# A change to a kernel

A Trainium2 kernel in raw Bass. Each change is traced through the code before it is run; then its result is given, and at the end why.

## The inputs

From the reference program:

~~~python
D_MODEL = 2048
BATCH = 1
SEQ = 256
DEPTH = 1
A_HEADS = 8
A_HEAD_DIM = 128
A_WIDTH = A_HEADS * A_HEAD_DIM
MOBA_BLOCK = 256
MOBA_TOPK = 3
MOBA_QBLOCK = 64
R_HEADS = 4
R_QK_DIM = 256
R_V_DIM = 512
R_QK_WIDTH = R_HEADS * R_QK_DIM
R_V_WIDTH = R_HEADS * R_V_DIM
R_CHUNK = 256
_FF_RAW = -(-8 * D_MODEL // 3)
D_FF = -(-_FF_RAW // 256) * 256
EPS = 1e-6
SEQ_ALIGN = 256
GLA_HEADS = 4
GLA_DK = 128
GLA_DV = 256
GLA_RANK = 16
GLA_TAU = 16.0
GLA_CHUNK = 64
DIFF_HEADS = 4
DIFF_DQK = 128
DIFF_DV = 2 * DIFF_DQK
Q_BLOCK = 128
D_FF_2 = 5632
CONV_W = 3
GLA_QK = GLA_HEADS * GLA_DK
GLA_V = GLA_HEADS * GLA_DV
DIFF_QK = DIFF_HEADS * 2 * DIFF_DQK
DIFF_V = DIFF_HEADS * DIFF_DV
MIX_WIDTH = GLA_V + DIFF_V
IN_SPLITS = (GLA_QK, GLA_QK, GLA_V, GLA_V, GLA_RANK, DIFF_QK, DIFF_QK, DIFF_V)
IN_COLS = sum(IN_SPLITS)
_drawn_inputs = setup_inputs
def setup_inputs(seed=0):
    out = dict(first_inputs(seed))
    for name, value in second_inputs(seed + 1).items():
        if name != "x":
            out[name + "_2"] = value
    return out
def setup_inputs(seed=0):
    import zlib
    import numpy as np
    out = dict(_drawn_inputs(seed))
    spreads = {}
    factors = {'q_norm': 8.0, 'k_norm': 8.0, 'b_alpha_2': 3.052, 'lambda_q1_2': 8.0, 'conv_b_2': 5.383}
    for name, (base, spread) in spreads.items():
        noise = np.random.default_rng([zlib.crc32(name.encode()), seed]).standard_normal(out[name].shape)
        drawn = base * np.exp(spread * noise) if base else spread * noise
        out[name] = __import__('jax').numpy.asarray(drawn.astype(out[name].dtype))
    for name, factor in factors.items():
        out[name] = (out[name] * factor).astype(out[name].dtype)
    return out
~~~

## The kernel

This version passes the check below. Parts that the changes do not touch are left out, as marked.

~~~python
from contextlib import ExitStack
import numpy as np
import concourse.bass as bass
from concourse import mybir
F32 = mybir.dt.float32
F32R = mybir.dt.float32r
ALU = mybir.AluOpType
ACT = mybir.ActivationFunctionType
AX = mybir.AxisListType
P = 128
SEQ = 256
NT = SEQ // P
DM = 2048
KT = DM // P
EPS = 1e-6
CHUNK = 1024
CPB = 8
SLOTS = 4
FF = 5632
FT = FF // P
FBLK = FF // 512
A_HEADS = 8
LATE = (0, 3, 4, 6)
TURNED_SCALE = (0, 3, 4, 6)
# ... lines 25 to 31 stand in the diff
A_SCALE = 128 ** -0.5
LAMBDA_INIT = 0.2
MASKED = 1e30
LEVELS = 7
# ... lines 36 to 38 left out
GAIN = {"mix": 0, "ffn": 16, "pre2": 32, "ffn2": 48, "q": 64, "k": 65, "lq1": 66, "lk1": 67, "lq2": 68, "lk2": 69}
GAIN_ROWS = 70
CONV_ROWS = 4 * FT
def shape_constants():
    i = np.arange(P)
    ident = np.eye(P)
# ... lines 45 to 69 left out
        self.eng, self.sem, self.base, self.k, self.at = eng, sem, 0, 0, None
# ... lines 71 to 79 left out
        self.base, self.k, self.at = self.base + self.k, 0, None
# ... lines 81 to 85 left out
        self.base, self.k, self.at = self.base + n * self.k, 0, None
def two_blocks(nc, a, out, c_first, c_decay, c_second):
    with ExitStack() as ctx:
# ... lines 89 to 91 left out
        def S(name):
            if name not in sems:
                sems[name] = ctx.enter_context(nc.semaphore(name))
            return sems[name]
# ... lines 96 to 98 left out
        hT = sb("hT", [P, KT, 2, SEQ], F32R)
# ... lines 100 to 102 left out
        resid = sb("resid", [P, NT, DM])
# ... lines 104 to 107 left out
        gains = sb("gains", [P, GAIN_ROWS])
        conv = sb("conv", [P, CONV_ROWS])
        small = sb("small", [P, 96])
        ident, ones = first[:, 0:P], first[:, P:2 * P]
# ... lines 112 to 116 left out
        rows_a = area[0].rearrange("p (t n) -> p t n", t=NT)
        tiles_b = area[1].rearrange("p (n t) -> p n t", t=SEQ)
        gv = area[1][:, 2048:].rearrange("p (t n) -> p t n", t=NT)
        rows_m = area[1].rearrange("p (t n) -> p t n", t=NT)
# ... lines 121 to 133 left out
        conv_in = temp[:, 0:4 * (2 + SEQ)].rearrange("p (f t) -> p f t", f=4)
# ... lines 135 to 141 left out
        ps = ctx.enter_context(nc.psum_tensor("ps", [P, 8, 512], F32))
        def halves(x):
            return x.rearrange("p (b a) -> p b a", b=2) if len(x.shape) == 2 else x.rearrange("p n (b a) -> p n b a", b=2)
        def in_turn(x):
            return x.rearrange("p (b a) -> p a b", b=2) if len(x.shape) == 2 else x.rearrange("p n (b a) -> p n a b", b=2)
        def halves_of(acc):
            return acc.rearrange("p (a b) -> p b a", b=2) if len(acc.shape) == 2 else acc.rearrange("p n (a b) -> p n b a", b=2)
        col = {}
# ... lines 150 to 153 left out
        sumsq = keep("sumsq", 2)
        rstd = keep("rstd", 2)
# ... lines 156 to 168 left out
        parts = keep("parts", 8)
# ... lines 170 to 177 left out
        eps = {n: keep(f"eps_{n}", 1) for n in ("head", "one", "gla", "diff")}
# ... lines 179 to 182 left out
        base, n_blocks = {}, 0
# ... lines 184 to 188 left out
        hi_ready, lo_ready, split_used = S("hi_ready"), S("lo_ready"), S("split_used")
        acc_freed = S("acc_freed")
# ... lines 191 to 196 left out
        gla_blocks = ("gg0", "gv1", "gg1")
        def gla_bank(h):
            return 4 if h < 3 else 0
        def gla_again(h):
# ... lines 201 to 206 stand in the diff
        block = ctx.enter_context(nc.Block())
        @block.sync
        def _(sp):
            def chunk_in(blk, c, src):
# ... lines 211 to 213 left out
                if len(src.shape) == 3:
                    dst = dst.rearrange("p (k n) -> p k n", k=2)[:, :, 0:src.shape[2]]
                sp.dma_start(dst, src).then_inc(loaded[c % SLOTS], 16)
# ... lines 217 to 225 left out
            def feed_in(name, w):
                with sp.Fori(0, FBLK) as i:
                    wide(base[name] + 2 * i, w, i * 512)
                    wide(base[name] + 2 * i + 1, w, FF + i * 512)
# ... lines 230 to 234 left out
            def x_piece(j):
                cs = slice(j * 2 * P, (j + 1) * 2 * P)
                if j >= 4:
                    sp.wait_ge(x_in[j % 4], 16)
                sp.dma_start(resid[:, :, cs], x_rows[:, :, cs]).then_inc(x_in[j % 4], 16)
# ... lines 240 to 276 left out
            for n, (q, t) in enumerate(((2, 0), (3, 0), (1, 1), (2, 1), (3, 1))):
                cs = slice(q * 512, q * 512 + 512)
                sp.wait_ge(S("y_ready"), n + 1)
                sp.dma_start(y_rows[:, t, cs], resid[:, t, cs]).then_inc(S("stored"), 16)
            sp.wait_ge(S("stored"), 16 * 8)
        @block.tensor
        def _(pe):
            def nothing(c):
                pass
            def acc_free(blk, all_of_them=False):
                if isinstance(blk, int) and blk == 0:
                    return
                pe.wait_ge(acc_freed, blk + 1 if all_of_them else blk)
            def chunk_ready(blk, c, turned, upto):
                if turned is not None:
                    pe.wait_ge(turned, upto)
                pe.wait_ge(lo_ready, blk * CPB + c + 1)
            def apart_chunk(c, par, turned):
                pe.wait_ge(turned, c + 1)
                for w, ready in ((whi, hi_ready), (wlo, lo_ready)):
                    pe.wait_ge(ready, c + 1)
                    for k2 in range(2):
                        kt = 2 * c + k2
                        for ft in range(4):
                            acc = ps[:, 4 * par + ft, :]
                            f = slice(k2 * 512 + ft * P, k2 * 512 + ft * P + P)
                            if w is whi:
                                mm = pe.matmul(acc, w[:, c, f], in_turn(hT[:, kt, :, :]), start=(kt == 0), stop=False)
# ... lines 305 to 311 stand in the diff
                for c in range(CPB):
                    if c < apart:
# ... lines 314 to 322 stand in the diff
                            if kt == 0 and bank_free is not None:
                                bank_free(ft)
                            pe.matmul(acc, whi[:, c % SLOTS, f], in_turn(hT[:, kt, :, :]), start=(kt == 0), stop=False)
                            mm = pe.matmul(acc[:, 0:SEQ], wlo[:, c % SLOTS, f], in_turn(hT[:, kt, 0, :]), start=False,
                                           stop=(kt == KT - 1))
                    mm.then_inc(split_used, 1)
                    side(c)
            def rows_mm(acc, x, t, c, f, start, stop):
                hi, lo = x[:, 0, t * P:t * P + P], x[:, 1, t * P:t * P + P]
                w_hi, w_lo = in_turn(whi[:, c % SLOTS, f]), in_turn(wlo[:, c % SLOTS, f])
                pe.matmul(acc, hi, w_hi, start=start, stop=False)
                pe.matmul(acc, hi, w_lo, start=False, stop=False)
                return pe.matmul(acc, lo, w_hi, start=False, stop=stop)
            def rows_block(blk, par, turned=None, side=nothing, whole=False, x=lambda kt: hT[:, kt, :, :]):
                acc_free(blk, whole)
                side(-1)
                for c in range(CPB):
                    chunk_ready(blk, c, turned, c + 1)
                    for k2 in range(2):
                        kt = 2 * c + k2
                        for t in range(NT):
                            mm = rows_mm(ps[:, 2 * par + t, :], x(kt), t, c,
# ... lines 345 to 351 stand in the diff
                for c in range(CPB if part is None else CPB - 2):
                    chunk_ready(blk, c, turned, turned0 + c // 2 + 1)
                    for hc in range(2):
                        if free is not None and c == 0:
                            free(hc)
                        for t in range(NT):
                            mm = rows_mm(ps[:, bank + 2 * hc + t, :], x(c), t, c,
                                         slice(hc * 512, hc * 512 + 512), c == 0, c == CPB - 1)
                    mm.then_inc(split_used, 1)
# ... lines 361 to 381 stand in the diff
                    with pe.Fori(start, n // 2) as i:
                        for par in range(2):
                            form(b + 2 * i + par, par, side=(lambda c: side(c, 2 * i + par)) if side else nothing)
            def turn_group(u, src, j, bank, rows, evicted=0):
                if u == 0:
                    pe.wait_ge(x_in[j % 4], 16 * (j // 4 + 1))
                else:
                    pe.wait_ge(S(f"{'norm_in' if u in LATE else 'rows'}{u}"), rows)
                if evicted:
                    pe.wait_ge(S(f"turned{u}"), evicted)
                for k2 in range(2):
                    for t in range(NT):
                        mm = pe.transpose(ps[:, bank, k2 * SEQ + t * P:k2 * SEQ + t * P + P],
                                          src[:, t, (2 * j + k2) * P:(2 * j + k2 + 1) * P], ident)
                mm.then_inc(S(f"turn{u}"), 1)
            def turn_ahead(u, src, done=0):
# ... lines 398 to 404 stand in the diff
                    if u in TURNED_SCALE and c == CPB - 1:
                        pe.wait_ge(S("scaled"), TURNED_SCALE.index(u) + 1)
                return side
# ... lines 408 to 410 left out
            def turn_gains(lo, hi, bank):
                pe.transpose(ps[:, bank, 0:hi - lo], g_rows[0:hi - lo, 3 if lo else 0, :],
                             ident[0:hi - lo, 0:hi - lo]).then_inc(S("gain_t"), 1)
            def first_side(c):
# ... lines 415 to 421 left out
                if c == CPB - 2:
                    pe.wait_ge(S("ones_in"), 16)
                    pe.wait_ge(S("diag"), 1)
                    pe.matmul(ps[:, 4, 0:SEQ], ones, scale_diag, start=True, stop=True).then_inc(S("scale"), 1)
# ... lines 426 to 655 left out
            def diff_attention(pos):
# ... lines 657 to 662 left out
                for h in at(pos, 7):
# ... lines 664 to 669 left out
                    mm.then_inc(S("d_turn"), 1)
                for h in at(pos, 3):
                    for c in range(2):
                        for t in range(NT):
                            mm = pe.matmul(ps[:, c, t * P:t * P + (t + 1) * P], tiles_a[:, 2 * h + c, t * P:t * P + P],
                                           tiles_a[:, 8 + 2 * h + c, 0:(t + 1) * P], start=True, stop=True)
                    mm.then_inc(S("d_score"), 1)
# ... lines 677 to 686 left out
            def last_gla(c):
                if c == 1:
                    pe.wait_ge(acc_freed, base["dv"] + 1)
# ... lines 690 to 693 left out
            def last_kept(n):
                def wait(hc):
                    if n == 0:
                        pe.wait_ge(S("turned5"), 4)
                        acc_free(base["o2"], hc == 1)
                        return
                    for kept in ("m_kept0", "m_kept1"):
                        pe.wait_ge(S(kept), 2 * n - 1 + hc)
                return wait
            for n in range(4):
# ... lines 704 to 721 stand in the diff
            own = Chain(act, S("act_own"))
            def nothing(k):
                pass
            def split(blk, c):
                act.wait_ge(loaded[c % SLOTS], 16 * (2 * blk + c // SLOTS + 1))
                if not (isinstance(blk, int) and blk * CPB + c < SLOTS):
                    act.wait_ge(split_used, blk * CPB + c - SLOTS + 1)
                act.activation(whi[:, c % SLOTS, :], raw[:, c % SLOTS, :], ACT.Copy).then_inc(hi_ready, 1)
# ... lines 730 to 739 left out
            def block_done(blk):
                act.wait_ge(split_used, (blk + 1) * CPB)
            def low_sums(blk, par, lo=lo_sum):
                block_done(blk)
                act.wait_ge(acc_freed, blk + 1)
# ... lines 745 to 747 left out
            def pairs(name, n, epilogue, side=None, first_side=None):
                b, start = base[name], 0
                if first_side is not None:
                    for par in range(2):
                        ahead(b + par, nothing if par else first_side)
                        epilogue(b + par, par, par)
                    start = 1
                if start < n // 2:
                    with act.Fori(start, n // 2) as i:
                        for par in range(2):
# ... lines 758 to 764 stand in the diff
                else:
                    for k2 in range(2):
                        ins = act.activation(dst[:, 2 * j + k2, 0, :], src[:, k2, :], ACT.Copy,
                                             scale=gains[:, col0 + 2 * j + k2:col0 + 2 * j + k2 + 1])
                ins.then_inc(S(f"turn_hi{u}"), 1)
            def turn_ahead(u, col0, done=0, todo=(), lead=3):
                def side(k):
                    for j in ((0, 1, 2) if k < 0 else (k + lead,)):
                        if done <= j < KT // 2:
# ... lines 774 to 780 stand in the diff
            def squares(u, src, q, width, ready):
                if u == 0:
                    for j in (2 * q, 2 * q + 1):
                        act.wait_ge(x_in[j % 4], 16 * (j // 4 + 1))
                else:
                    act.wait_ge(S(f"norm_in{u}"), ready)
                for t in range(NT):
                    ins = act.activation(rows_a[:, t, q * width:(q + 1) * width], src(t, q), ACT.Square,
                                         accum_out=parts[:, 4 * t + q:4 * t + q + 1])
                ins.then_inc(S("norm_part"), 1)
            def root(u):
                act.wait_ge(S("norm_sum"), NORMS.index(u) + 1)
                act.activation(sumsq, sumsq, ACT.Sqrt, bias=eps["one"], scale=1.0 / DM).then_inc(S("norm_sq"), 1)
            def root_ready():
                act.activation(warm, eps["one"], ACT.Sqrt)
            def resid_cols(t, q):
                return resid[:, t, q * 512:q * 512 + 512]
            act.sem_inc(S("gate1"), 1)
# ... lines 799 to 918 left out
            def feed_in(name, gate, first_side, stage_u):
                b = base[name]
                def pair(i, side):
                    ahead(b + 2 * i, side)
                    low_sums(b + 2 * i, 0)
                    ahead(b + 2 * i + 1, lambda k: gate(k, i))
                    low_sums(b + 2 * i + 1, 1)
                pair(0, first_side)
                pair(1, first_stage(stage_u))
                with act.Fori(2, FBLK) as i:
                    pair(i, nothing)
# ... lines 930 to 1028 left out
            def diff_attention(pos):
# ... lines 1030 to 1035 left out
                for h in at(pos, 7):
                    act.wait_ge(S("d_turn"), h + 1)
                    act.activation(dT[:, 0:SEQ], ps[:, 2, 0:SEQ], ACT.Copy)
                    act.activation(dT[:, SEQ + P:], ps[:, 2, SEQ + P:], ACT.Copy).then_inc(S("d_pT"), 1)
                for h in at(pos, 4):
                    act.wait_ge(S("d_top"), h + 1)
                    for t in range(NT):
                        for c in range(2):
                            kept = s_both[:, c, t * P:t * P + (t + 1) * P]
                            ins = act.activation(kept, kept, ACT.Exp, bias=negtop4[:, 2 * t + c:2 * t + c + 1], scale=A_SCALE,
                                                 accum_out=total4[:, 2 * t + c:2 * t + c + 1])
# ... lines 1047 to 1054 left out
                    norm_gla(G_HEADS - 2)
            ahead(base["dv"], last_gla)
            late_rows(dv, ACT.Copy)(base["dv"], 2, 0)
            ahead(base["dv"] + 1, diff_attention)
# ... lines 1059 to 1064 stand in the diff
            for n in range(4):
                blk = base["o2"] + n
                for k in range(CPB - 2):
                    if k < SLOTS:
                        split(blk, k + SLOTS)
                    else:
# ... lines 1071 to 1090 stand in the diff
                        diff_attention(8 * n + c + SLOTS + CPB)
            def gelu_gate(k, i):
                if k in (4, 5):
                    if k == 4:
# ... lines 1095 to 1101 left out
            def last_square(q, t):
                return act.activation(rows_d[:, t, q * 512:q * 512 + 512], ps[:, 2 * q + t, :], ACT.Square,
                                      accum_out=parts[:, 4 * t + q:4 * t + q + 1])
            def first_squares():
                act.wait_ge(split_used, (base["fo2"] + FBLK) * CPB - 4)
                for q in range(2):
                    for t in range(NT):
                        ins = last_square(q, t)
                    ins.then_inc(S("norm_part"), 1)
                root_ready()
            def last_sq(q, t):
                if q + t < 4:
                    act.wait_ge(S("fo2_part"), 2 * t + q - 1)
                else:
                    act.wait_ge(split_used, (base["fo2"] + FBLK) * CPB)
                last_square(q, t).then_inc(S("last_sq"), 1)
            def last_root(t):
                act.wait_ge(S("norm_sum"), NORMS.index(8) + 1 + t)
                act.activation(sumsq[:, t:t + 1], sumsq[:, t:t + 1], ACT.Sqrt, bias=eps["one"], scale=1.0 / DM).then_inc(S("norm_sq"), 1)
            def last_scaled(q, t):
                act.wait_ge(S("y_rstd"), t + 1)
                tile = rows_a[:, t, q * 512:q * 512 + 512]
                act.activation(tile, tile, ACT.Copy, scale=rstd[:, t:t + 1]).then_inc(S("y_scaled"), 1)
            def last_squares():
# ... lines 1126 to 1133 left out
                last_scaled(0, 1)
                for n, (q, t) in enumerate(POOL_TILES):
                    act.wait_ge(S("y_pool"), n + 1)
                    act.dma_start(y_rows[:, t, q * 512:q * 512 + 512], resid[:, t, q * 512:q * 512 + 512]).then_inc(S("stored"), 16)
# ... lines 1138 to 1145 stand in the diff
                else:
                    later(k)
            feed_in("ff2", gelu_gate, turn_ff2, 1)
            feed_out("fo2", 1, True, lambda k: first_squares() if k == SLOTS - 1 else None)
            last_squares()
        @block.vector
        def _(dve):
            own = Chain(dve, S("dve_own"))
            def nothing(k):
                pass
            def split(blk, c):
                dve.wait_ge(hi_ready, blk * CPB + c + 1)
                dve.tensor_tensor(wlo[:, c % SLOTS, :], raw[:, c % SLOTS, :], whi[:, c % SLOTS, :].bitcast(F32),
                                  ALU.subtract).then_inc(lo_ready, 1)
# ... lines 1160 to 1169 left out
            def block_done(blk):
                dve.wait_ge(split_used, (blk + 1) * CPB)
            def pairs(name, n, epilogue, side=None, first_side=None, per=0):
                b, start = base[name], 0
                if first_side is not None:
                    for par in range(2):
                        ahead(b + par, nothing if par else first_side)
                        epilogue(b + par, par, par)
                    start = 1
                if start < n // 2:
                    with dve.Fori(start, n // 2) as i:
                        own.begin(i - start, 2 * per)
                        for par in range(2):
                            ahead(b + 2 * i + par, (lambda k: side(k, 2 * i + par)) if side else nothing)
                            epilogue(b + 2 * i + par, par, 2 * i + par)
                    own.end(n // 2 - start)
            def add_low(blk, par, nth, dst, lo=lo_sum):
                dve.wait_ge(lo_copied, nth + 1)
# ... lines 1188 to 1194 stand in the diff
                else:
                    for k2 in range(2):
                        kt = 2 * j + k2
                        ins = dve.scalar_tensor_tensor(dst[:, kt, 1, :], src[:, k2, :], gains[:, col0 + kt:col0 + kt + 1],
                                                       dst[:, kt, 0, :].bitcast(F32), ALU.mult, ALU.subtract)
                ins.then_inc(S(f"turned{u}"), 1)
            def turn_ahead(u, col0, done=0, first=nothing, then=nothing, turn_before=(), lead=3):
                def side(k):
                    for j in ((0, 1, 2) if k < 0 else (k + lead,)):
                        if j not in turn_before:
                            first(j)
                        if done <= j < KT // 2:
                            turn_group(u, j, 4 + j % 4, hT, col0)
                        if j in turn_before:
                            first(j)
                        then(j)
                    if u in LATE:
                        late_scale(u, k)
                return side
            def late_scale(u, k):
# ... lines 1215 to 1219 left out
                if k == CPB - 3 and u in TURNED_SCALE:
                    dve.wait_ge(S("scale"), TURNED_SCALE.index(u) + 1)
                    own(dve.tensor_copy(scale_row, ps[:, 4, 0:SEQ]))
                    dve.sem_inc(S("scaled"), 1)
            def scaled(x):
                return dve.tensor_tensor(x, x, scale_row.rearrange("p (f t) -> p f t", f=1).to_broadcast([P, 4, SEQ]), ALU.mult)
            def row_scale(u, to=rstd, meanwhile=None):
                dve.wait_ge(S("norm_part"), 4 * NORMS.index(u) + 4)
                dve.tensor_reduce(sumsq, parts.rearrange("p (t q) -> p t q", q=4), AX.X, ALU.add).then_inc(S("norm_sum"), 1)
                if meanwhile is not None:
                    meanwhile()
                dve.wait_ge(S("norm_sq"), NORMS.index(u) + 1)
                own(dve.reciprocal(to, sumsq))
# ... lines 1233 to 1417 left out
            def feed_in(name, u, first_side, gate_sum, up_sum, per, side2, n_cols):
                b = base[name]
                def pair(i, side):
                    ahead(b + 2 * i, side)
                    gate_sum(b + 2 * i, i, n_cols + 2 * i)
                    ahead(b + 2 * i + 1, lambda k: side2(k, i))
                    up_sum(b + 2 * i + 1, i, n_cols + 2 * i + 1)
                pair(0, first_side)
                pair(1, lambda k: stage(u, 0, 0) if k == 4 else None)
                with dve.Fori(2, FBLK) as i:
                    own.begin(i - 2, per)
                    pair(i, nothing)
                own.end(FBLK - 2)
# ... lines 1431 to 1562 left out
            def diff_attention(pos):
# ... lines 1564 to 1576 left out
                for h in at(pos, 3):
                    dve.wait_ge(S("d_score"), h + 1)
                    for t in range(NT):
                        cs = slice(t * P, t * P + (t + 1) * P)
# ... lines 1581 to 1586 left out
                    dve.tensor_scalar(negtop4, top4, -A_SCALE, None, ALU.mult).then_inc(S("d_top"), 1)
                for h in at(pos, 5):
# ... lines 1589 to 1597 left out
                    for t in range(NT):
                        ins = dve.scalar_tensor_tensor(diff[:, kept[t]], s_both[:, 1, kept[t]], recip4[:, 2 * t + 1:2 * t + 2],
                                                       diff[:, kept[t]], ALU.mult, ALU.add)
# ... lines 1601 to 1603 left out
                if k == 4:
                    head_out(G_HEADS - 2)
            ahead(base["dv"], last_gla)
            ahead(base["dv"] + 1, diff_attention)
# ... lines 1608 to 1614 stand in the diff
                cs = slice(n % 2 * CHUNK + hc * 512, n % 2 * CHUNK + hc * 512 + 512)
                bank = 0 if n == 3 else 4
                if n >= 2:
                    m = halves(rows_m[:, :, cs])
# ... lines 1619 to 1624 stand in the diff
                    if k < SLOTS:
                        split(blk, k + SLOTS)
                    else:
                        split(blk + 1, k - SLOTS)
                    diff_attention(8 * n + k + CPB)
                    if n == 3 and k in (3, 4):
# ... lines 1631 to 1649 stand in the diff
                        dve.wait_ge(S("m_kept0"), 2 * n + 2)
                    else:
                        dve.wait_ge(S("norm_in7"), 2)
                    dve.sem_inc(acc_freed, 1)
# ... lines 1654 to 1672 stand in the diff
            def gain_next(j):
                if j in (2, 3):
                    m_gain(j)
            def conv_sum(blk, i, nth):
                own(add_low(blk, 0, nth, conv_in[:, :, 2:]))
                dve.sem_inc(acc_freed, 1)
                own(scaled(conv_in[:, :, 2:]))
            def convolve(tap, i):
# ... lines 1681 to 1684 left out
                for f in range(4):
                    src = conv_in[:, f, tap:tap + SEQ]
                    w = conv[:, bass.ds(tap * FT + 4 * i + f, 1)]
                    dst = gate_t[:, f * SEQ:f * SEQ + SEQ]
                    if tap == 0:
                        ins = dve.tensor_scalar(dst, src, w, None, ALU.mult)
                    else:
                        ins = dve.scalar_tensor_tensor(dst, src, w, dst, ALU.mult, ALU.add)
                if tap < 2:
                    own(ins)
                else:
                    ins.then_inc(S("conv_done"), 1)
            def up_ready(blk, i, nth):
# ... lines 1698 to 1704 stand in the diff
                return halves_of(ps[:, 2 * q + t, :])
            def out_gain(q, t):
                return dve.tensor_tensor(out_tile(q, t), halves_of(ps[:, 2 * q + t, :]),
                                         halves(area_g[:, q * 512:q * 512 + 512]), ALU.mult)
            def out_gains(k):
                if k == 4:
                    dve.wait_ge(S("post_in2"), 16)
                    for q in range(2):
                        dve.wait_ge(S("norm_part"), 4 * NORMS.index(8) + q + 1)
# ... lines 1714 to 1716 left out
            def out_rstd(t):
                dve.tensor_reduce(sumsq[:, t:t + 1], parts[:, 4 * t:4 * t + 4], AX.X, ALU.add).then_inc(S("norm_sum"), 1)
            def out_sum(q, t):
                cs = slice(q * 512, q * 512 + 512)
                r = halves(resid[:, t, cs])
                dve.scalar_tensor_tensor(r, out_tile(q, t), rstd[:, t:t + 1], r, ALU.mult, ALU.add).then_inc(S("y_ready"), 1)
            for t in range(NT):
# ... lines 1724 to 1730 left out
                dve.wait_ge(S("norm_sq"), NORMS.index(8) + 1 + t)
                dve.reciprocal(rstd[:, t:t + 1], sumsq[:, t:t + 1]).then_inc(S("y_rstd"), 1)
# ... lines 1733 to 1738 left out
        def _(pool):
# ... lines 1740 to 1756 left out
            pool.wait_ge(acc_freed, base["va"] + 3)
# ... lines 1758 to 1774 left out
            pool.dma_start(resid[:, :, :], x_rows).then_inc(S("x_again"), 16)
            prod = area_d[:, 3072:4096].rearrange("p (f t) -> p f t", f=4)
            up4 = up_t.rearrange("p (f t) -> p f t", f=4)
            def hidden_of(u, name):
                with pool.Fori(0, FBLK) as i:
                    pool.wait_ge(S(f"gate{u}"), i + 2)
                    pool.wait_ge(acc_freed, base[name] + 2 * i + 3)
                    pool.tensor_tensor(hidden[:, bass.ds(4 * i, 4), :], up4, prod, ALU.mult).then_inc(S(f"hidden{u}"), 1)
# ... lines 1783 to 1785 left out
                .then_inc(S("ga_in"), 16)
            pool.wait_ge(S("staged0"), FBLK)
            for n, name in enumerate(("gla_norm_2", "diff_norm_2")):
# ... lines 1789 to 1795 stand in the diff
                pool.wait_ge(S("y_scaled"), n + 1)
                r = halves(resid[:, t, q * 512:q * 512 + 512])
                pool.tensor_tensor(r, r, halves(rows_a[:, t, q * 512:q * 512 + 512]), ALU.add).then_inc(S("y_pool"), 1)
# ... lines 1799 to 1818 left out
~~~

## The check

Each version is built for the chip and then run in the instruction-level simulator with its race detector on. The run must end, and the outputs must be finite and agree with the reference within bounds. A version can fail by a data race, a semaphore race, a deadlock, NaN or inf, wrong values, a read of memory that it has not written, or a refusal by the build. The simulator fills memory that was never written with NaN and refuses most reads of bytes that still belong to an earlier tile.

## Change 1, to the kernel above

~~~diff
--- before.py
+++ after.py
@@ -25,7 +25,7 @@
 HOSTED = 4
 POOL_TILES = ((0, 0), (1, 0), (0, 1))
 NORM_AT = (2, 5, 9, 13)
-NORMS = (0, 3, 4, 7, 6, 8)
+NORMS = (0, 3, 4, 6, 8)
 R_HEADS = 4
 G_HEADS = 4
 D_HEADS = 4
@@ -201,6 +201,8 @@
             return 4 if h < 2 else 3
         def sum_bank(h, t):
             return gla_bank(h) if t == 0 or h < 2 else (2 if h == 2 else 6)
+        def entry_bank(k2, t):
+            return 6 + k2 if t else 4
         def out_bank(h):
             return 7 if h < 2 else 3
         g_rows = area_g[:, 0:4 * P].rearrange("p (n d) -> p n d", d=P)
@@ -305,7 +307,7 @@
                             else:
                                 mm = pe.matmul(acc[:, 0:SEQ], w[:, c, f], in_turn(hT[:, kt, 0, :]), start=False, stop=False)
                 return mm
-            def cols_block(blk, par, turned=None, side=nothing, whole=False, tiles=4, bank_free=None, apart=0):
+            def cols_block(blk, par, turned=None, side=nothing, whole=False, tiles=4, bank_free=None, apart=0, entry=None):
                 if whole is not None:
                     acc_free(blk, whole)
                 side(-1)
@@ -314,9 +316,14 @@
                         apart_chunk(c, par, turned).then_inc(split_used, 1)
                         side(c)
                         continue
-                    chunk_ready(blk, c, turned, c + 1)
+                    if entry is not None and c == 0:
+                        chunk_ready(blk, c, entry, 1)
+                    else:
+                        chunk_ready(blk, c, turned, c + 1)
                     for k2 in range(2):
                         kt = 2 * c + k2
+                        if entry is not None and kt == 1:
+                            pe.wait_ge(turned, 1)
                         for ft in range(tiles):
                             acc = ps[:, 4 * par + ft, :]
                             f = slice(k2 * 512 + ft * P, k2 * 512 + ft * P + P)
@@ -345,7 +352,7 @@
                                          slice(k2 * 512, k2 * 512 + 512), kt == 0, kt == KT - 1)
                     mm.then_inc(split_used, 1)
                     side(c)
-            def tall_block(blk, bank, x, side=nothing, turned=None, turned0=0, free=None, whole=True, part=None):
+            def tall_block(blk, bank, x, side=nothing, turned=None, turned0=0, free=None, whole=True, part=None, by_token=False):
                 side(-1)
                 if free is None:
                     acc_free(blk, whole)
@@ -361,21 +368,20 @@
                     side(c)
                 if part is not None:
                     chunk_ready(blk, CPB - 1, turned, turned0 + CPB // 2)
-                    for hc in range(2):
-                        for t in range(NT):
-                            for c in (CPB - 2, CPB - 1):
-                                mm = rows_mm(ps[:, bank + 2 * hc + t, :], x(c), t, c,
-                                             slice(hc * 512, hc * 512 + 512), False, c == CPB - 1)
-                                if hc == 1 and t == 1:
-                                    mm.then_inc(split_used, 1)
-                            if hc + t == 1:
-                                mm.then_inc(part, 1)
+                    for hc, t in ((0, 0), (1, 0), (0, 1), (1, 1)) if by_token else ((0, 0), (0, 1), (1, 0), (1, 1)):
+                        for c in (CPB - 2, CPB - 1):
+                            mm = rows_mm(ps[:, bank + 2 * hc + t, :], x(c), t, c,
+                                         slice(hc * 512, hc * 512 + 512), False, c == CPB - 1)
+                            if hc == 1 and t == 1:
+                                mm.then_inc(split_used, 1)
+                        if hc + t == 1 or (by_token and hc + t == 0):
+                            mm.then_inc(part, 1)
                     side(CPB - 2)
                     side(CPB - 1)
-            def pairs(name, n, form, side=None, first_side=None, turned=None, whole=True):
+            def pairs(name, n, form, side=None, first_side=None, turned=None, whole=True, first_form=None):
                 b, start = base[name], 0
                 if first_side is not None:
-                    form(b, 0, turned=turned, side=first_side, whole=whole)
+                    (first_form or form)(b, 0, turned=turned, side=first_side, whole=whole)
                     form(b + 1, 1)
                     start = 1
                 if start < n // 2:
@@ -398,7 +404,7 @@
                 def side(c):
                     for j in ((0, 1) if c < 0 else (c + 2,)):
                         if done <= j < KT // 2:
-                            turn_group(u, src, j, 4 + j % 4, j // 2 + (2 if u == 6 and j else 1), max(0, j - 3))
+                            turn_group(u, src, j, 4 + j % 4, j // 2 + 1, max(0, j - 3))
                     if u in TURNED_SCALE and c == CPB - 2:
                         pe.wait_ge(S("diag"), TURNED_SCALE.index(u) + 1)
                         pe.matmul(ps[:, 4, 0:SEQ], ones, scale_diag, start=True, stop=True).then_inc(S("scale"), 1)
@@ -704,18 +710,31 @@
                 tall_block(base["o2"] + n, 0 if n == 3 else 4, lambda c: hT[:, 8 * (n // 2) + c, :, :],
                            side=lambda c: diff_attention(8 * n + c + CPB) if c >= 0 else None,
                            turned=S("turned5") if n in (0, 2) else None, turned0=4 * (n // 2),
-                           free=last_kept(n) if n < 3 else None, whole=False, part=S("o2_part"))
+                           free=last_kept(n) if n < 3 else None, whole=False, part=S("o2_part"), by_token=(n == 3))
             def keep_warm(n):
                 for _ in range(n):
                     pe.matmul(ps[:, 3, 0:SEQ], ident, first[:, 0:SEQ], start=True, stop=True)
             later = turn_ahead(6, resid)
+            def turn_entry(t, k2s, upto):
+                pe.wait_ge(S("entry_x"), upto)
+                for k2 in k2s:
+                    mm = pe.transpose(ps[:, entry_bank(k2, t), k2 * SEQ + t * P:k2 * SEQ + t * P + P],
+                                      resid[:, t, k2 * P:k2 * P + P], ident)
+                mm.then_inc(S("entry_turn"), 1)
             def turn_ff2(c):
                 if c < 0:
-                    keep_warm(5)
-                later(c)
-                if c < 0:
                     keep_warm(1)
-            pairs("ff2", 2 * FBLK, cols_block, first_side=turn_ff2, turned=S("turned6"))
+                    turn_entry(0, (0, 1), 1)
+                    keep_warm(3)
+                    turn_entry(1, (0,), 2)
+                    turn_entry(1, (1,), 3)
+                    turn_group(6, resid, 1, 5, 1)
+                    keep_warm(1)
+                else:
+                    later(c)
+            def entry_block(blk, par, **how):
+                cols_block(blk, par, entry=None if par else S("entry_lo"), **how)
+            pairs("ff2", 2 * FBLK, cols_block, first_side=turn_ff2, turned=S("turned6"), first_form=entry_block)
             feed_out("fo2", 1, part=S("fo2_part"))
         @block.scalar
         def _(act):
@@ -758,7 +777,7 @@
                             ahead(b + 2 * i + par, (lambda k: side(k, 2 * i + par)) if side else nothing)
                             epilogue(b + 2 * i + par, par, 2 * i + par)
             def turn_group(u, j, bank, dst, col0=None):
-                act.wait_ge(S(f"turn{u}"), j + 1)
+                act.wait_ge(S(f"turn{u}"), j if u == 6 else j + 1)
                 src = ps[:, bank, :].rearrange("p (k t) -> p k t", k=2)
                 if col0 is None:
                     ins = act.activation(dst[:, 2 * j:2 * j + 2, 0, :], src, ACT.Copy)
@@ -774,7 +793,7 @@
                             turn_group(u, j, 4 + j % 4, hT, col0)
                     if u in LATE:
                         if k in todo:
-                            squares(u, resid_cols, k, 512, k + (2 if u == 6 else 1))
+                            squares(u, resid_cols, k, 512, k + 1)
                         if k == 3:
                             root(u)
                 return side
@@ -1059,6 +1078,9 @@
             late_rows(dv, ACT.Copy)(base["dv"] + 1, 3, 1)
             def m_cols(t, q):
                 return rows_m[:, t, q * 512:q * 512 + 512]
+            def m_square(q, t):
+                return act.activation(rows_a[:, t, q * 512:q * 512 + 512], m_cols(t, q), ACT.Square,
+                                      accum_out=parts[:, 4 * t + q:4 * t + q + 1])
             def keep_m(n, hc):
                 at = n * CHUNK + hc * 512
                 act.activation(halves(rows_m[:, 0, at:at + 512]), halves_of(ps[:, 4 + 2 * hc, :]), ACT.Copy).then_inc(S("m_kept0"), 1)
@@ -1071,20 +1093,23 @@
                         split(blk + 1, k - SLOTS)
                     diff_attention(8 * n + k + CPB)
                     if n == 3 and k in (1, 2):
-                        squares(7, m_cols, k - 1, 512, k)
+                        for t in range(NT):
+                            act.wait_ge(S("norm_in7"), k)
+                            ins = m_square(k - 1, t)
+                        ins.then_inc(S("m_square"), 1)
                 if n < 2:
                     act.wait_ge(S("o2_part"), 2 * n + 1)
                     keep_m(n, 0)
                     act.wait_ge(S("o2_part"), 2 * n + 2)
                     keep_m(n, 1)
                 if n == 3:
-                    squares(7, m_cols, 2, 512, 3)
-                    for t in range(NT):
-                        act.wait_ge(S("norm_in7"), 4 + t)
-                        ins = act.activation(rows_a[:, t, 1536:2048], m_cols(t, 3), ACT.Square,
-                                             accum_out=parts[:, 4 * t + 3:4 * t + 4])
-                    ins.then_inc(S("norm_part"), 1)
-                    root(7)
+                    for t in range(NT):
+                        for q in (2, 3):
+                            act.wait_ge(S("norm_in7"), 2 * t + q + 1)
+                            m_square(q, t).then_inc(S("m_square"), 1)
+                        act.wait_ge(S("m_sum"), t + 1)
+                        act.activation(sumsq[:, t:t + 1], sumsq[:, t:t + 1], ACT.Sqrt, bias=eps["one"], scale=1.0 / DM)\
+                            .then_inc(S("m_root"), 1)
                 else:
                     for c in (2, 3):
                         split(blk + 1, c)
@@ -1138,8 +1163,12 @@
             later = turn_ahead(6, GAIN["ffn2"], 3, range(4))
             def turn_ff2(k):
                 if k < 0:
-                    for j in range(2):
-                        turn_group(6, j, 4 + j, hT, GAIN["ffn2"])
+                    for n, (t, k2) in enumerate(((0, 0), (0, 1), (1, 0), (1, 1))):
+                        act.wait_ge(S("entry_turn"), max(1, n))
+                        ts = slice(t * P, t * P + P)
+                        act.activation(hT[:, k2, 0, ts], ps[:, entry_bank(k2, t), k2 * SEQ + t * P:k2 * SEQ + t * P + P], ACT.Copy,
+                                       scale=gains[:, GAIN["ffn2"] + k2:GAIN["ffn2"] + k2 + 1]).then_inc(S("entry_hi"), 1)
+                    turn_group(6, 1, 5, hT, GAIN["ffn2"])
                     for c in (2, 3):
                         split(base["ff2"], c)
                     turn_group(6, 2, 6, hT, GAIN["ffn2"])
@@ -1188,7 +1217,7 @@
                 return dve.tensor_tensor(halves(dst), halves_of(ps[:, 4 * par:4 * par + 4, 0:SEQ]),
                                          halves(lo.rearrange("p (f t) -> p f t", f=4)), ALU.add)
             def turn_group(u, j, bank, dst, col0=None):
-                dve.wait_ge(S(f"turn_hi{u}"), j + 1)
+                dve.wait_ge(S(f"turn_hi{u}"), j if u == 6 else j + 1)
                 src = ps[:, bank, :].rearrange("p (k t) -> p k t", k=2)
                 if col0 is None:
                     ins = dve.tensor_tensor(dst[:, 2 * j:2 * j + 2, 1, :], src, dst[:, 2 * j:2 * j + 2, 0, :].bitcast(F32), ALU.subtract)
@@ -1608,7 +1637,7 @@
             def row_gain(q):
                 return area_g[:, q * 512:q * 512 + 512].rearrange("p (t n) -> p t n", t=1).to_broadcast([P, NT, 512])
             def m_gain(q):
-                dve.wait_ge(S("norm_part"), 4 * NORMS.index(7) + q + 1)
+                dve.wait_ge(S("m_square"), (1, 2, 5, 6)[q])
                 m = rows_m[:, :, q * 512:q * 512 + 512]
                 own(dve.tensor_tensor(m, m, row_gain(q), ALU.mult))
             def keep_m(n, hc):
@@ -1619,6 +1648,35 @@
                     dve.tensor_tensor(m, m, halves_of(ps[:, bank + 2 * hc:bank + 2 * hc + 2, :]), ALU.add).then_inc(S("norm_in7"), 1)
                 else:
                     dve.tensor_copy(halves(rows_m[:, 1, cs]), halves_of(ps[:, bank + 2 * hc + 1, :])).then_inc(S("m_kept1"), 1)
+            def add_m(q, t, upto):
+                if upto is None:
+                    block_done(base["o2"] + 3)
+                else:
+                    dve.wait_ge(S("o2_part"), upto)
+                m = halves(rows_m[:, t, q * 512:q * 512 + 512])
+                dve.tensor_tensor(m, m, halves_of(ps[:, 2 * q - 4 + t, :]), ALU.add).then_inc(S("norm_in7"), 1)
+            def m_sum(t):
+                dve.wait_ge(S("m_square"), 4 + 2 * t)
+                dve.tensor_reduce(sumsq[:, t:t + 1], parts[:, 4 * t:4 * t + 4], AX.X, ALU.add).then_inc(S("m_sum"), 1)
+            def m_rstd(t):
+                dve.wait_ge(S("m_root"), t + 1)
+                own(dve.reciprocal(rstd[:, t:t + 1], sumsq[:, t:t + 1]))
+            def entry_x(t, lo, hi):
+                dve.scalar_tensor_tensor(resid[:, t, lo:hi], rows_m[:, t, lo:hi], rstd[:, t:t + 1], resid[:, t, lo:hi],
+                                         ALU.mult, ALU.add).then_inc(S("entry_x"), 1)
+            def last_m(blk):
+                add_m(2, 0, 7)
+                add_m(3, 0, 8)
+                m_sum(0)
+                add_m(2, 1, 9)
+                m_rstd(0)
+                add_m(3, 1, None)
+                dve.wait_ge(S("norm_in7"), 6)
+                dve.sem_inc(acc_freed, 1)
+                entry_x(0, 0, SEQ)
+                own(dve.memset(conv_in[:, :, 0:2], 0.0))
+                m_sum(1)
+                m_rstd(1)
             for n in range(4):
                 blk = base["o2"] + n
                 for k in range(CPB - 2):
@@ -1631,19 +1689,11 @@
                         if k == 3:
                             dve.wait_ge(S("post_in"), 16)
                         m_gain(k - 3)
-                dve.wait_ge(S("o2_part"), 2 * n + 1)
-                keep_m(n, 0)
                 if n == 3:
-                    for t in range(NT):
-                        if t == 0:
-                            dve.wait_ge(S("o2_part"), 2 * n + 2)
-                        else:
-                            block_done(blk)
-                        m = halves(rows_m[:, t, 1536:2048])
-                        dve.tensor_tensor(m, m, halves_of(ps[:, 2 + t, :]), ALU.add).then_inc(S("norm_in7"), 1)
-                    dve.wait_ge(S("norm_in7"), 5)
-                    dve.sem_inc(acc_freed, 1)
+                    last_m(blk)
                 else:
+                    dve.wait_ge(S("o2_part"), 2 * n + 1)
+                    keep_m(n, 0)
                     block_done(blk)
                     keep_m(n, 1)
                     if n < 2:
@@ -1654,19 +1704,29 @@
                     for c in (2, 3):
                         split(blk + 1, c)
                         diff_attention(8 * n + c + SLOTS + CPB)
-            own(dve.memset(conv_in[:, :, 0:2], 0.0))
-            row_scale(7)
+            def entry_low(k2, t):
+                dve.wait_ge(S("entry_hi"), 3 + k2 if t else 2)
+                ts = slice(t * P, t * P + P)
+                col = GAIN["ffn2"] + k2
+                return dve.scalar_tensor_tensor(hT[:, k2, 1, ts], ps[:, entry_bank(k2, t), k2 * SEQ + t * P:k2 * SEQ + t * P + P],
+                                                gains[:, col:col + 1], hT[:, k2, 0, ts].bitcast(F32), ALU.mult, ALU.subtract)
             def post_norm(j):
+                if j == 0:
+                    entry_x(1, 0, P)
+                    entry_x(1, P, 2 * P)
+                    entry_low(0, 0)
+                    entry_low(1, 0)
+                    entry_low(0, 1).then_inc(S("entry_lo"), 1)
+                    entry_low(1, 1).then_inc(S("turned6"), 1)
                 before = {0: 0, 2: 1, 3: 2, 4: 3}
                 if j not in before:
                     return
                 q = before[j]
-                for half in range(2 if q == 0 else 1):
-                    cs = slice(half * SEQ, half * SEQ + SEQ) if q == 0 else slice(q * 512, q * 512 + 512)
-                    for t in range(NT):
-                        ins = dve.scalar_tensor_tensor(resid[:, t, cs], rows_m[:, t, cs], rstd[:, t:t + 1], resid[:, t, cs],
-                                                       ALU.mult, ALU.add)
-                    ins.then_inc(S("norm_in6"), 1)
+                cs = slice(SEQ, 2 * SEQ) if q == 0 else slice(q * 512, q * 512 + 512)
+                for t in range(NT):
+                    ins = dve.scalar_tensor_tensor(resid[:, t, cs], rows_m[:, t, cs], rstd[:, t:t + 1], resid[:, t, cs],
+                                                   ALU.mult, ALU.add)
+                ins.then_inc(S("norm_in6"), 1)
                 if q == 1:
                     for c in (2, 3):
                         split(base["ff2"], c)
@@ -1698,7 +1758,7 @@
                 dve.wait_ge(S("hidden1"), i + 1)
                 own(add_low(blk, 1, nth, prod_t))
                 scaled(prod_t).then_inc(acc_freed, 1)
-            feed_in("ff2", 1, turn_ahead(6, GAIN["ffn2"], 0, post_norm, gain_next, (4,)), conv_sum, up_ready, 5, convolve, n_cols)
+            feed_in("ff2", 1, turn_ahead(6, GAIN["ffn2"], 1, post_norm, gain_next, (4,)), conv_sum, up_ready, 5, convolve, n_cols)
             def out_tile(q, t):
                 if (q, t) in POOL_TILES:
                     return halves(rows_a[:, t, q * 512:q * 512 + 512])
@@ -1789,7 +1849,7 @@
                 pool.dma_start(free_c[:, 1280 + n * SEQ:1280 + (n + 1) * SEQ], a[name].to_broadcast([P, SEQ])).then_inc(S("norms_in"), 16)
             pool.wait_ge(S("d_p"), D_HEADS)
             pool.dma_start(area_g[:, :], a["attn_post_norm_2"].to_broadcast([P, DM])).then_inc(S("post_in"), 16)
-            pool.wait_ge(S("norm_in6"), 5)
+            pool.wait_ge(S("norm_in6"), 4)
             pool.dma_start(area_g[:, :], a["ffn_post_norm_2"].to_broadcast([P, DM])).then_inc(S("post_in2"), 16)
             hidden_of(1, "ff2")
             for n, (q, t) in enumerate(POOL_TILES):
~~~

### Trace

1. Hunks in order.
 - `NORMS` drops 7, so index(6) becomes 3 and index(8) becomes 4.
 - `entry_bank` picks PSUM bank 4 for t=0 and banks 6 or 7 for t=1.
 - `cols_block` gains `entry`. `tall_block` gains `by_token` (`split_used`, `part`). PE `pairs` gains `first_form`.
 - PE `turn_ahead` asks `j // 2 + 1` of `norm_in6`. `turn_entry` and `turn_ff2` use `entry_x`, `entry_turn` and banks 3 to 7.
 - ACT: `turn_group` waits for j when u == 6; squares ask k+1; `m_square`, `m_sum` and `m_root` replace `squares(7)` and `root(7)`; the entry copies inc `entry_hi`.
 - DVE: `m_gain` thresholds, `last_m`, `entry_x`, `entry_low`, a reshaped `post_norm`, and `turn_ahead` done=1.
 - Pool: `norm_in6` 5 becomes 4.

2. `NORMS` counts. Norms 0, 3 and 4 give 12 `norm_part`. Norm 6 adds four through `todo=range(4)`, giving 16, which equals 4*3+4. `out_gains` waits 4*4+q+1 = 17 and 18, met by the two incs in `first_squares`. `norm_sum` and `norm_sq` reach 4 after norm 6; `last_root` waits 5 and 6. Since 7 no longer increments these, the counts agree.

3. `by_token`, n=3. Earlier blocks leave `o2_part` at 6. The order is (hc,t) = (0,0), (1,0), (0,1), (1,1), with incs to 7, 8, 9 after the first three, since `hc + t == 0` or 1. Banks are `0 + 2*hc + t` = 0, 2, 1, 3. `add_m(2,0,7)` reads bank 2*2-4+0 = 0; `add_m(3,0,8)` bank 2; `add_m(2,1,9)` bank 1; `add_m(3,1,None)` bank 3 after `block_done`. Does DVE meet PE in a bank? PE is in 2 while DVE reads 0, in 1 while DVE reads 2, in 3 while DVE reads 1, and a bank is read only after its own inc. `split_used` still gets its last two incs on (1,1), the final pair. The default order is the old nesting, so other users see no change.

4. The m-norm handshake. `norm_in7` stands at 2 after n=2; `add_m` takes it to 3, 4, 5, 6. ACT at n=3: k=1 and 2 give `m_square` 1 and 2; then `2 * t + q + 1` waits 3, 4 for t=0, giving `m_square` 3, 4, then `m_sum` >= 1. DVE issues two adds, then `m_sum(0)` waits `4 + 2 * t` = 4, met without anything later. ACT's Sqrt gives `m_root` 1. DVE does `add_m(2,1)` (5), `m_rstd(0)` and `add_m(3,1)` (6). ACT squares to 5 and 6; `m_sum(1)` waits 6; `m_root` becomes 2; `m_rstd(1)` follows. No cycle. `m_gain` thresholds (1,2,5,6): q=2 for t=1 is the fifth square and q=3 for t=1 the sixth, so no quarter is overwritten before both tokens are squared.

5. The freeing wait. `dve.wait_ge(S("norm_in7"), 6)` precedes `dve.sem_inc(acc_freed, 1)`, covering all four reads of banks 0 to 3. PE's first ff2 block has `whole=True`, so `acc_free` comes before `side(-1)`; `keep_warm` into bank 3 cannot meet `add_m(3,1)`. Banks 4 to 7 were released after `wait_ge(S("norm_in7"), 2)`. The early use of banks 6 and 7 is behind the same gate.

6. First entry data. `entry_x(0, 0, SEQ)` reads `rows_m` q=0, gained through `own` at k=3, and `rstd[:,0]`, made through `own`. It incs `entry_x` to 1; the two t=1 halves give 2 and 3. `turn_entry` waits 1, 2, 3 and reads exactly those columns. Bank 4 gets columns 0:128 and 256:384, bank 6 columns 128:256, bank 7 columns 384:512. ACT waits `max(1, n)` = 1, 1, 2, 3 and reads the same slices under the same formula; no unwritten column is read.

7. Could ACT and DVE read one bank together, which the Trainium skill (PSUM page) lists as a collision even for two reads? Bank 4: `entry_low(0,0)` waits `entry_hi` 2, after both ACT reads. Bank 6: waits 3. Bank 7: waits 4. PE meanwhile writes 6, 7, 5, with `entry_turn` incremented after each bank's last transpose. Closed by `3 + k2 if t else 2`.

8. Is a bank refilled too early? PE reaches `later(0)`, j=2, bank 6 with `evicted` 0, only after chunk 0, which waited `entry_lo` >= 1 and at kt=1 `turned6` >= 1. The first follows `entry_low(0,1)`, bank 6's last reader; the second follows `entry_low(1,1)`, bank 7's. j=4 into bank 4 waits `turned6` >= 1, behind both bank 4 readers in DVE's FIFO. j=5 waits 2, group 1's own inc. For kt=0 both token halves of hi and lo are ordered through `entry_lo`, since DVE itself waited on `entry_hi`.

9. Renumbering for u=6. PE increments `turn6` only for j=1..7, so group j gives j, as ACT now waits; `turn_hi6` likewise for DVE. `turned6` gets 1 from the entry, then 2 to 8, so `chunk_ready` with c+1 stays right. `norm_in6` now counts four: columns 256:512, then q=1, 2, 3. j=1 needs 1, j=2 and 3 need 2, j=6 and 7 need 4. Squares k=0 wait 1; columns 0:256 come from earlier DVE instructions, and the skill calls VectorE's queue strict FIFO. Pool's 4 comes after `m_gain(3)`, the last reader of that gain row.

10. Deadlock walk at entry. DVE: `entry_x` 2 and 3, then `entry_low` waits on `entry_hi`. PE needs only `entry_x` up to `entry_turn` 3; ACT then reaches `entry_hi` 4; DVE gives `turned6` 1 and `norm_in6` 1; PE transposes group 1; ACT copies it and splits chunks 2 and 3. DVE turns group 1 and does q=1 (`norm_in6` 2), splits 2 and 3, then waits `turn_hi6` 2. PE runs chunk 0 (its low part was split at n=3, k=4) and transposes group 2. Progress holds. hT[0:2] is overwritten only after `entry_turn`, behind all o2 matmuls on PE.

11. Operands. `entry_low` has one PSUM tensor, a [P,1] scalar and an SBUF tensor, the shape of the existing `turn_group`. The memset of `conv_in` moves behind `entry_x(0, 0, SEQ)` on the same engine. The `own.begin` loop body is not altered. Seven semaphores are added; the total cannot be formed from the printed lines.

12. Forecast: a pass. The riskiest access is the refill of banks 6 and 7 with `evicted` 0, closed by the `entry_lo` and `turned6` waits in chunk 0. What remains uncertain is a left-out line that counts on an old total.

Verdict before the run: it passes the check (chance of passing: 85 in 100).

### Result

The version passed the check.

## Why change 1 passed

A near version failed with a data race:

~~~text
PsumBankConflict: PSUM bank conflict (core 0): DVE READ(ps) and the earlier Activation READ(ps) both use PSUM bank 4, partitions 0-31, and nothing orders them: the earlier instruction is Activation instruction #1057 and engine DVE is only synchronized with Activation instructions through #1056.
Prior Instruction I-12251 : ACT Activation wait:S[entry_turn]>=1 out=[dt.float32r@hT_set+512:[[8192, 128], [1, 128]]] in=[dt.float32@ps_set+2304:[[4096, 128], [1, 128]], 0, dt.float32@gains_set+49:[[70, 128], [1, 1]], 0] func=ActivationFunctionType.Copy  update:S[entry_hi]++1
[cut]
~~~

From that version to this one:

~~~diff
--- before.py
+++ after.py
@@ -202,4 +202,6 @@
         def sum_bank(h, t):
             return gla_bank(h) if t == 0 or h < 2 else (2 if h == 2 else 6)
+        def entry_bank(k2, t):
+            return 6 + k2 if t else 4
         def out_bank(h):
             return 7 if h < 2 else 3
@@ -717,5 +719,5 @@
                 pe.wait_ge(S("entry_x"), upto)
                 for k2 in k2s:
-                    mm = pe.transpose(ps[:, 4, k2 * SEQ + t * P:k2 * SEQ + t * P + P],
+                    mm = pe.transpose(ps[:, entry_bank(k2, t), k2 * SEQ + t * P:k2 * SEQ + t * P + P],
                                       resid[:, t, k2 * P:k2 * P + P], ident)
                 mm.then_inc(S("entry_turn"), 1)
@@ -1165,5 +1167,5 @@
                         act.wait_ge(S("entry_turn"), max(1, n))
                         ts = slice(t * P, t * P + P)
-                        act.activation(hT[:, k2, 0, ts], ps[:, 4, k2 * SEQ + t * P:k2 * SEQ + t * P + P], ACT.Copy,
+                        act.activation(hT[:, k2, 0, ts], ps[:, entry_bank(k2, t), k2 * SEQ + t * P:k2 * SEQ + t * P + P], ACT.Copy,
                                        scale=gains[:, GAIN["ffn2"] + k2:GAIN["ffn2"] + k2 + 1]).then_inc(S("entry_hi"), 1)
                     turn_group(6, 1, 5, hT, GAIN["ffn2"])
@@ -1704,8 +1706,8 @@
                         diff_attention(8 * n + c + SLOTS + CPB)
             def entry_low(k2, t):
-                dve.wait_ge(S("entry_hi"), 2 * t + k2 + 1)
+                dve.wait_ge(S("entry_hi"), 3 + k2 if t else 2)
                 ts = slice(t * P, t * P + P)
                 col = GAIN["ffn2"] + k2
-                return dve.scalar_tensor_tensor(hT[:, k2, 1, ts], ps[:, 4, k2 * SEQ + t * P:k2 * SEQ + t * P + P],
+                return dve.scalar_tensor_tensor(hT[:, k2, 1, ts], ps[:, entry_bank(k2, t), k2 * SEQ + t * P:k2 * SEQ + t * P + P],
                                                 gains[:, col:col + 1], hT[:, k2, 0, ts].bitcast(F32), ALU.mult, ALU.subtract)
             def post_norm(j):
~~~

The place where the change could most easily have broken is the entry turn, where four transposed pieces pass from PE to ACT to DVE in parts: PE signals the two t=0 pieces together and each t=1 piece alone. In the near version all four sat in `ps[:, 4, ...]`, and `entry_low` waited `2 * t + k2 + 1`, so `entry_low(0, 0)` could start at `entry_hi` 1 while ACT was still reading the second piece of the same bank.

The message shows this conflict. DVE's read and ACT instruction #1057 both use bank 4, and DVE is synchronized only through #1056. The prior instruction reads `ps_set+2304`, which is bank 4 (2048) plus column 256, the piece k2=1, t=0. The DVE instruction is not printed; it is likely `entry_low(0, 0)`.

The rule is in the message, and the PSUM page states it too: two engines on one bank and quadrant at the same time collide, reads against reads included.

Here `return 6 + k2 if t else 4` leaves bank 4 only the two t=0 pieces and gives each t=1 piece its own bank. `dve.wait_ge(S("entry_hi"), 3 + k2 if t else 2)` then holds DVE until ACT has read every piece in the bank: 2 for bank 4, 3 for bank 6, 4 for bank 7.

On a chip. No chip run of this version is shown, and a pass in the simulator leaves that open.

The trace in hindsight. The forecast was right. Step 7 decided it: it asked whether ACT and DVE could read one bank together, and closed banks 4, 6 and 7 with thresholds 2, 3 and 4, which recount correctly. Step 8 covers the refill of banks 6 and 7, which rests on the `entry_lo` and `turned6` waits in chunk 0. The counts in steps 2, 3, 4 and 9 hold on recount: 16 `norm_part` before the last norm, `o2_part` 7 to 9, `norm_in7` 3 to 6, `turned6` 1 to 8. One detail of step 7 is false: PE's write to bank 5 is signalled by `turn6` in `turn_group`, not by `entry_turn`, which covers only banks 4, 6 and 7; the conclusion of the step does not rest on it. The last step named the refill as riskiest, while the near version broke on the shared read that step 7 closed. The pass settles the doubt about old totals in left-out lines, and the semaphore total of step 11.

To carry over. When a PSUM handoff between two reading engines is split into finer pieces, check for each bank that the second reader's wait covers the first reader's last read of that bank, not just of its own columns.
